# A change to a kernel

A Trainium2 kernel in Tile for eight cores. Each change is traced through the code before it is run; then its result is given, and at the end why.

## The inputs

From the reference program:

~~~python
D_MODEL = 1024
BATCH = 1
SEQ = 1024
DEPTH = 1
CHUNK = 64
N_META = 16
DN_HEADS = 8
DN_DK = 128
DN_DV = 256
DN_CONV = 4
DN_QK = DN_HEADS * DN_DK
DN_V = DN_HEADS * DN_DV
SB_HEADS = 8
SB_DH = 128
SB_W = SB_HEADS * SB_DH
SB_BLOCK = 128
D_FF = -(-8 * D_MODEL // (3 * 256)) * 256
PROJ_WIDTH = 2 * DN_QK + 2 * DN_V + 2 * DN_HEADS + 3 * SB_W + 2 * D_MODEL
RMS_EPS = 1e-6
L2_EPS = 1e-6
kernel_name = 'hybrid_gdn_stickbreak_block'
_drawn_inputs = setup_float32
def setup_float32(seed: int = 0) -> dict:
    key = jax.random.key(0)
    ks = jax.random.split(key, 20)
    f32 = jnp.float32
    def nrm(k, shape, fan_in):
        return jax.random.normal(k, shape, f32) * (fan_in ** -0.5)
    def gain(k, n):
        return 1.0 + 0.02 * jax.random.normal(k, (DEPTH, n), f32)
    dt = jnp.exp(jax.random.uniform(ks[7], (DEPTH, DN_HEADS), f32) * (math.log(0.1) - math.log(1e-3)) + math.log(1e-3))
    return {
        'x': jax.random.normal(ks[0], (BATCH, SEQ, D_MODEL), f32),
        'meta_tokens': jax.random.normal(ks[1], (N_META, D_MODEL), f32),
        'norm_mix_gain': gain(ks[2], D_MODEL),
        'w_in': nrm(ks[3], (DEPTH, D_MODEL, PROJ_WIDTH), D_MODEL),
        'conv_q': nrm(ks[4], (DEPTH, DN_CONV, DN_QK), DN_CONV),
        'conv_k': nrm(ks[5], (DEPTH, DN_CONV, DN_QK), DN_CONV),
        'conv_v': nrm(ks[6], (DEPTH, DN_CONV, DN_V), DN_CONV),
        'dn_a_log': jnp.log(jax.random.uniform(ks[8], (DEPTH, DN_HEADS), f32, 1.0, 16.0)),
        'dn_dt_bias': dt + jnp.log(-jnp.expm1(-dt)),
        'dn_out_norm_gain': gain(ks[9], DN_DV),
        'sb_q_norm_gain': gain(ks[10], SB_DH),
        'sb_k_norm_gain': gain(ks[11], SB_DH),
        'w_branch_dn': nrm(ks[12], (DEPTH, DN_V, D_MODEL), DN_V),
        'w_branch_sb': nrm(ks[13], (DEPTH, SB_W, D_MODEL), SB_W),
        'w_out': nrm(ks[14], (DEPTH, D_MODEL, D_MODEL), D_MODEL),
        'norm_ffn_gain': gain(ks[15], D_MODEL),
        'w_ffn_in': nrm(ks[16], (DEPTH, D_MODEL, 2 * D_FF), D_MODEL),
        'w_ffn_out': nrm(ks[17], (DEPTH, D_FF, D_MODEL), D_FF),
    }
def setup_float32(seed=0):
    import zlib
    import numpy as np
    out = dict(_drawn_inputs(seed))
    spreads = {}
    factors = {'norm_mix_gain': 3.92,
     'dn_out_norm_gain': 8.0,
     'sb_q_norm_gain': 24.999,
     'sb_k_norm_gain': 25.452,
     'norm_ffn_gain': 12.824}
    for name, (base, spread) in spreads.items():
        noise = np.random.default_rng([zlib.crc32(name.encode()), seed]).standard_normal(out[name].shape)
        drawn = base * np.exp(spread * noise) if base else spread * noise
        out[name] = __import__('jax').numpy.asarray(drawn.astype(out[name].dtype))
    for name, factor in factors.items():
        out[name] = (out[name] * factor).astype(out[name].dtype)
    return out
def setup_inputs():
    return {k: jnp.asarray(v).astype(jnp.bfloat16) for k, v in setup_float32(0).items()}
~~~

## The kernel

This version passes the check below.

~~~python
from contextlib import ExitStack
import numpy as np
import ml_dtypes
import concourse.bass as bass
from concourse.bass import opposite_side
import concourse.tile as tile
from concourse import mybir
from concourse.kernels.custom_comms.mesh import tile_mesh_alltoall_device, tile_mesh_allgather_device
BF = mybir.dt.bfloat16
F32 = mybir.dt.float32
AF = mybir.ActivationFunctionType
OP = mybir.AluOpType
GROUPS = [list(range(8))]
EIGHT = ("core_a", "core_b", "hbm")
P = 128
NC = 9
T = NC * P
PAD = 112
EPS = 1e-6
NEG = -1e30
O_DQ, O_DK, O_DV, O_DZ, O_AB, O_SQ, O_SK, O_SV, O_GD, O_GS = 0, 1024, 2048, 4096, 6144, 6160, 7184, 8208, 9232, 10256
W_Q, W_K, W_V, W_SQ, W_Z, W_SK, W_SV, W_A, W_B, W_N = 0, 128, 256, 512, 640, 896, 1024, 1152, 1153, 1154
D_FF = 2816
def input_shard_spec():
    return {
        "conv_q": (None, None, EIGHT),
        "conv_k": (None, None, EIGHT),
        "conv_v": (None, None, EIGHT),
        "dn_a_log": (None, EIGHT),
        "dn_dt_bias": (None, EIGHT),
    }
def _tables():
    r = np.arange(P)
    j, i = r[:, None], r[None, :]
    t = [
        (j == i).astype(np.float32),
        (j <= i).astype(np.float32),
        np.where(j < i, 0.0, NEG),
        np.where(j <= i, 0.0, NEG),
        np.where(i < j, 0.0, NEG),
    ]
    for lv in range(7):
        b = 1 << lv
        same = (j // (2 * b)) == (i // (2 * b))
        t.append(-1.0 * (same & ((j // b) % 2 == 0) & ((i // b) % 2 == 1)))
    return np.concatenate(t, axis=1).astype(ml_dtypes.bfloat16)
R_MIX, R_FFN, R_DNG, R_SBQ, R_SBK, R_CQ, R_CK, R_CV, R_N = 0, 8, 16, 18, 19, 20, 24, 28, 36
def flat(ap):
    return ap.rearrange("p a b -> p (a b)")
def kernel(tc, ins, outs):
    nc = tc.nc
    out = outs[0]
    pid_s = nc.sync.partition_id()
    pid_p = nc.gpsimd.partition_id()
    table = nc.inline_tensor(_tables())
    NT = 12
    right = opposite_side(nc.default_side)
    with (
        tc.sbuf_pool(name="const", bufs=1) as cst,
        tc.sbuf_pool(name="exch", bufs=1) as exch,
        tc.psum_pool(name="dn", bufs=4) as dnp,
        tc.psum_pool(name="fl", bufs=2) as flp,
        tc.psum_pool(name="tp", bufs=2) as tpp,
        nc.allow_non_contiguous_dma(reason="small columns"),
        nc.allow_low_precision(reason="bf16 compute"),
    ):
        def DN():
            return dnp.tile([P, 512], F32, name="psd", tag="dn")
        def FL():
            return flp.tile([P, 512], F32, name="psf", tag="fl")
        def TP():
            return tpp.tile([P, 8, P], BF, name="pst", tag="tp")
        send_d = exch.tile([P, 8, 256], BF, name="send_d")
        recv_d = exch.tile([P, 8, 256], BF, name="recv_d")
        send_s = exch.tile([P, 8, P], BF, name="send_s")
        recv_s = exch.tile([P, 8, P], BF, name="recv_s")
        sgt = exch.tile([P, 16, P], BF, name="sgt")
        tab = cst.tile([P, NT, P], BF, name="tab")
        id32 = cst.tile([P, P], F32, name="id32")
        tri32 = cst.tile([P, P], F32, name="tri32")
        ones32 = cst.tile([P, P], F32, name="ones32")
        onesb = cst.tile([P, P], BF, name="onesb")
        rowsb = cst.tile([P, P], BF, name="rowsb")
        gf = cst.tile([P, R_N], F32, name="gf")
        dec = cst.tile([P, 2], BF, name="dec")
        decf = cst.tile([P, 2], F32, name="decf")
        negA = cst.tile([P, 1], F32, name="negA")
        sgain = cst.tile([P, 1], F32, name="sgain")
        ident = tab[:, 0, :]
        st = ExitStack()
        p1 = st.enter_context(tc.sbuf_pool(name="p1", bufs=1))
        pS = st.enter_context(tc.sbuf_pool(name="pS", bufs=1))
        stE = ExitStack()
        pE = stE.enter_context(tc.sbuf_pool(name="pE", bufs=1))
        stG = ExitStack()
        pG = stG.enter_context(tc.sbuf_pool(name="pG", bufs=1, side=right))
        stA = ExitStack()
        pA = stA.enter_context(tc.sbuf_pool(name="pA", bufs=1, side=right))
        def gunit(name):
            return pG.tile([P, 8, 1024], BF, name=name, tag="wG", bufs=2)
        win = ins["w_in"][0].rearrange("(k p) c -> p k c", p=P)
        xr = ins["x"][0].rearrange("(n p) d -> p n d", p=P)
        hnT = pA.tile([P, 8, T], BF, name="hnT")
        Wh = pA.tile([P, 8, W_N], BF, name="Wh")
        wab = pA.tile([P, 8, 16], BF, name="wab")
        xm = pA.tile([P, 1024], BF, name="xm")
        xall = gunit("xall")
        mhalf = cst.tile([P, 8], F32, name="mhalf")
        nc.vector.memset(mhalf[:], -0.5)
        def rsq(dst, src):
            nc.gpsimd.tensor_scalar_add(dst, src, EPS)
            nc.gpsimd.tensor_tensor(dst, dst, mhalf[:, 0:dst.shape[-1]], OP.pow)
        nc.scalar.preload_act_table(AF.Silu)
        nc.vector.memset(rowsb[:], 0.0)
        nc.vector.memset(xm[:], 0.0)
        nc.scalar.dma_start(out=flat(tab[:]), in_=table[:, :])
        for h0, h1 in ((0, 1), (1, 2), (2, 4), (4, 6), (6, 8)):
            nc.sync.dma_start(out=xall[:, h0:h1, :], in_=xr[:, h0:h1, :])
            if h0 == 1:
                nc.sync.dma_start(out=xm[PAD:, :], in_=ins["meta_tokens"][:, :])
        for r0, n, name in ((R_MIX, 8, "norm_mix_gain"), (R_DNG, 2, "dn_out_norm_gain"), (R_SBQ, 1, "sb_q_norm_gain"),
                            (R_SBK, 1, "sb_k_norm_gain"), (R_FFN, 8, "norm_ffn_gain")):
            eng = nc.scalar if r0 == R_MIX else nc.gpsimd
            eng.dma_start(out=rowsb[r0:r0 + n, :], in_=ins[name][0].rearrange("(k p) -> k p", p=P))
        nc.scalar.dma_start(out=rowsb[R_CQ:R_CQ + 4, :], in_=ins["conv_q"][0])
        nc.scalar.dma_start(out=rowsb[R_CK:R_CK + 4, :], in_=ins["conv_k"][0])
        for v in range(2):
            nc.scalar.dma_start(out=rowsb[R_CV + 4 * v:R_CV + 4 * v + 4, :], in_=ins["conv_v"][0][:, v * P:(v + 1) * P])
        nc.gpsimd.dma_start(out=dec[:, 0:1], in_=ins["dn_a_log"][:, :].to_broadcast([P, 1]))
        nc.gpsimd.dma_start(out=dec[:, 1:2], in_=ins["dn_dt_bias"][:, :].to_broadcast([P, 1]))
        def wload(dst, off, w):
            nc.sync.dma_start(out=Wh[:, :, dst:dst + w], in_=win[:, :, bass.ds(pid_s * w + off, w)])
        wload(W_K, O_DK, P)
        wload(W_Q, O_DQ, P)
        nc.sync.dma_start(out=wab[:], in_=win[:, :, O_AB:O_AB + 16])
        wload(W_V, O_DV, 256)
        wgd = gunit("wgd")
        nc.sync.dma_start(out=wgd[:], in_=win[:, :, O_GD:O_GD + 1024])
        wload(W_SQ, O_SQ, P)
        wload(W_SK, O_SK, P)
        wload(W_Z, O_DZ, 256)
        wload(W_SV, O_SV, P)
        wgs = gunit("wgs")
        nc.sync.dma_start(out=wgs[:], in_=win[:, :, O_GS:O_GS + 1024])
        nc.vector.memset(ones32[:], 1.0)
        nc.vector.memset(onesb[:], 1.0)
        nc.vector.tensor_copy(id32[:], tab[:, 0, :])
        nc.vector.tensor_copy(tri32[:], tab[:, 1, :])
        pr = TP()
        nc.tensor.transpose(pr[:, 0, :], rowsb[:], ident)
        nc.vector.tensor_copy(gf[:], pr[:, 0, 0:R_N])
        nc.vector.tensor_copy(decf[:], dec[:])
        nc.vector.tensor_mul(sgain[:], gf[:, R_SBQ:R_SBQ + 1], gf[:, R_SBK:R_SBK + 1])
        nc.gpsimd.tensor_copy(Wh[:, :, W_A:W_A + 1], wab[:, :, bass.ds(pid_p, 1)])
        nc.gpsimd.tensor_copy(Wh[:, :, W_B:W_B + 1], wab[:, :, bass.ds(pid_p + 8, 1)])
        ssq = p1.tile([P, NC], F32, name="ssq")
        rstd = p1.tile([P, NC], F32, name="rstd")
        gmix = gf[:, R_MIX:R_MIX + 8].unsqueeze(2).to_broadcast([P, 8, P])
        for n in (1, 2, 0, 3, 4, 5, 6, 7, 8):
            xt = xm[:] if n == 0 else xall[:, n - 1, :]
            junk = pA.tile([P, 1024], BF, name="junk", tag="junk", bufs=2)
            nc.scalar.activation(junk[:], xt, AF.Square, scale=1.0 / 32.0, accum_out=ssq[:, n:n + 1])
            rsq(rstd[:, n:n + 1], ssq[:, n:n + 1])
            xs = pA.tile([P, 1024], BF, name="xs", tag="xs", bufs=2)
            if n in (4, 6, 8):
                nc.scalar.activation(xs[:], xt, AF.Copy, scale=rstd[:, n:n + 1])
            else:
                nc.vector.tensor_scalar(xs[:], xt, rstd[:, n:n + 1], None, OP.mult)
            pt = TP()
            for k in range(8):
                nc.tensor.transpose(pt[:, k, :], xs[:, k * P:(k + 1) * P], ident)
            nc.vector.tensor_tensor(hnT[:, :, n * P:(n + 1) * P], pt[:], gmix, OP.mult)
        own = cst.tile([P, 8, P], BF, name="own")
        nc.gpsimd.tensor_copy(own[:], hnT[:, :, bass.ds(pid_p * P + P, P)])
        PIECES = ((PAD, P), (P, 5 * P), (5 * P, T))
        def proj(ps, woff, lo, hi):
            for k in range(8):
                nc.tensor.matmul(ps[:, 0:hi - lo], lhsT=Wh[:, k, woff:woff + P], rhs=hnT[:, k, lo:hi], start=(k == 0), stop=(k == 7))
        pre = pE.tile([P, 4, T], BF, name="pre")
        nc.gpsimd.memset(pre[:, :, 0:PAD], 0.0)
        kq = p1.tile([P, NC, 2, P], BF, name="kq")
        vT = p1.tile([P, 2, T], BF, name="vT", tag="t4608")
        nc.gpsimd.memset(kq[:, 0, :, :], 0.0)
        nc.gpsimd.memset(vT[:, :, 0:PAD], 0.0)
        def conv(ps, a, lo, hi):
            for j in range(4):
                nc.tensor.matmul(ps[:, 0:hi - lo], lhsT=diagw[:, a, j, :], rhs=pre[:, a, lo - 3 + j:hi - 3 + j], start=(j == 0), stop=(j == 3))
        diagw = pE.tile([P, 4, 4, P], BF, name="diagw")
        for a, r0 in ((1, R_CK), (0, R_CQ), (2, R_CV), (3, R_CV + 4)):
            for b in range(4):
                nc.vector.tensor_scalar(diagw[:, a, b, :], ident, gf[:, r0 + b:r0 + b + 1], None, OP.mult)
        for pi, (lo, hi) in enumerate(PIECES):
            for a, woff in ((1, W_K), (0, W_Q)):
                ps = DN()
                proj(ps, woff, lo, hi)
                if a == 1:
                    nc.vector.tensor_copy(pre[:, a, lo:hi], ps[:, 0:hi - lo])
                else:
                    nc.scalar.copy(pre[:, a, lo:hi], ps[:, 0:hi - lo])
        psab = FL()
        ab = p1.tile([P, 2, NC], F32, name="ab")
        for c in range(NC):
            for k in range(8):
                nc.tensor.matmul(psab[:, 2 * c:2 * c + 2], lhsT=hnT[:, k, c * P:(c + 1) * P], rhs=Wh[:, k, W_A:W_A + 2], start=(k == 0), stop=(k == 7), skip_group_check=True)
        nc.vector.tensor_copy(ab[:], psab[:, 0:2 * NC].rearrange("p (c t) -> p t c", t=2))
        sqkq = pE.tile([P, NC, 2, P], BF, name="sqkq")
        for pi, (lo, hi) in enumerate(PIECES):
            for a in (1, 0):
                if a == 0 and pi == 0:
                    continue
                ps = DN()
                conv(ps, a, lo, hi)
                s = 1 - a
                if pi == 0:
                    silu = nc.scalar.activation(kq[:, 0, s, PAD:], ps[:, 0:hi - lo], AF.Silu)
                else:
                    c0 = lo // P
                    silu = nc.scalar.activation(kq[:, c0:c0 + 4, s, :], ps[:].rearrange("p (c t) -> p c t", t=P), AF.Silu)
            c0, c1 = (0, 1) if pi == 0 else (lo // P, lo // P + 4)
            nc.vector.tensor_tensor(sqkq[:, c0:c1, :, :], kq[:, c0:c1, :, :], kq[:, c0:c1, :, :], OP.mult)
        pss = DN()
        for c in range(NC):
            for s in range(2):
                nc.tensor.matmul(pss[:, 16 * s + c:16 * s + c + 1], lhsT=sqkq[:, c, s, :], rhs=onesb[:, 0:1], start=True, stop=True, skip_group_check=True)
        lnr = p1.tile([P, 2, NC], F32, name="lnr")
        sp = p1.tile([P, 2, NC], F32, name="sp")
        spa = p1.tile([P, 2, NC], F32, name="spa")
        nc.vector.tensor_scalar(ab[:, 0, :], ab[:, 0, :], decf[:, 1:2], None, OP.add)
        nc.vector.tensor_scalar_mul(ab[:, 1, :], ab[:, 1, :], -1.0)
        nc.vector.scalar_tensor_tensor(spa[:], ab[:], -1.0, ab[:], OP.mult, OP.min)
        with tc.issue_after(silu.ins):
            pre_t = nc.scalar.preload_act_table_set("natural_log_exp_and_others")
        with tc.issue_after(pre_t.ins):
            nc.scalar.activation(negA[:], decf[:, 0:1], AF.Exp)
            nc.scalar.activation(spa[:], spa[:], AF.Exp)
            nc.scalar.activation(spa[:], spa[:], AF.Ln, bias=1.0)
            nc.vector.tensor_scalar_add(lnr[:], pss[:, 0:32].rearrange("p (s c) -> p s c", s=2)[:, :, 0:NC], EPS)
            nc.scalar.activation(lnr[:], lnr[:], AF.Ln)
        nc.vector.tensor_scalar_mul(negA[:], negA[:], -1.0)
        nc.vector.scalar_tensor_tensor(sp[:], ab[:], 0.0, spa[:], OP.max, OP.add)
        g = p1.tile([P, NC], F32, name="g")
        nc.vector.tensor_scalar(g[:], sp[:, 0, :], negA[:, 0:1], None, OP.mult)
        psg = DN()
        nc.tensor.matmul(psg[:, 0:NC], lhsT=tri32[:], rhs=g[:], start=True, stop=True, skip_group_check=True)
        nc.tensor.matmul(psg[:, 16:16 + NC], lhsT=ones32[:], rhs=g[:], start=True, stop=True, skip_group_check=True)
        cols = p1.tile([P, 6, NC], F32, name="cols")
        ecol = p1.tile([P, 6, NC], F32, name="ecol")
        gc = p1.tile([P, NC], F32, name="gc")
        nc.vector.tensor_copy(gc[:], psg[:, 0:NC])
        nc.vector.tensor_copy(cols[:, 2, :], psg[:, 16:16 + NC])
        nc.vector.tensor_scalar_mul(cols[:, 4, :], sp[:, 1, :], -1.0)
        nc.vector.tensor_scalar_mul(lnr[:], lnr[:], -0.5)
        nc.vector.tensor_sub(cols[:, 5, :], lnr[:, 0, :], gc[:])
        nc.vector.tensor_add(cols[:, 0, :], gc[:], lnr[:, 0, :])
        nc.vector.tensor_add(cols[:, 0, :], cols[:, 0, :], cols[:, 4, :])
        nc.vector.scalar_tensor_tensor(cols[:, 1, :], gc[:], -0.5 * float(np.log(128.0)), lnr[:, 1, :], OP.add, OP.add)
        nc.vector.tensor_add(cols[:, 3, :], cols[:, 5, :], cols[:, 2, :])
        LA = p1.tile([P, NC, 2, P], BF, name="LA")
        for c in range(NC):
            psb = DN()
            nc.tensor.matmul(psb[:, 0:256], lhsT=ident, rhs=flat(tab[:, 2:4, :]), start=True, stop=False, skip_group_check=True)
            for s in range(2):
                nc.tensor.matmul(psb[:, s * P:(s + 1) * P], lhsT=cols[:, s, c:c + 1].to_broadcast([P, P]), rhs=id32[:], start=False, stop=(s == 1), skip_group_check=True)
            D = pA.tile([P, 256], F32, name="D", tag="D", bufs=2)
            d_last = nc.scalar.activation(D[:], psb[:, 0:256], AF.Exp, bias=cols[:, 5, c:c + 1])
            psk = DN()
            nc.tensor.matmul(psk[:, 0:256], lhsT=kq[:, c, 0, :], rhs=flat(kq[:, c, :, :]), start=True, stop=True)
            nc.vector.tensor_mul(flat(LA[:, c, :, :]), psk[:, 0:256], D[:])
        with tc.issue_after(d_last.ins):
            d_last = nc.scalar.activation(ecol[:, 0:5, :], cols[:, 0:5, :], AF.Exp)
        nc.vector.tensor_scalar_mul(ecol[:, 0, :], ecol[:, 0, :], -1.0)
        G3 = ((0, 3), (3, 6), (6, 9))
        Xt = p1.tile([P, NC, P], BF, name="Xt", tag="t2304")
        X = [Xt[:, c0:c1, :] for (c0, c1) in G3]
        Y = [p1.tile([P, 3, P], BF, name=f"Y{i}") for i in range(3)]
        def um(gi, lv):
            c0 = G3[gi][0]
            t = pA.tile([P, 3, P], BF, name="UM", tag=f"UM{gi}", bufs=(1, 2, 2)[gi])
            if gi >= 1:
                for q in range(3):
                    nc.gpsimd.tensor_mul(t[:, q, :], LA[:, c0 + q, 0, :], tab[:, 5 + lv, :])
            else:
                nc.vector.tensor_tensor(t[:], LA[:, c0:c0 + 3, 0, :], tab[:, 5 + lv:6 + lv, :].to_broadcast([P, 3, P]), OP.mult)
            return t
        def mm3(lhs, rhs, add=None):
            ps = DN()
            if add is not None:
                nc.tensor.matmul(ps[:, 0:384], lhsT=ident, rhs=flat(add), start=True, stop=False, skip_group_check=True)
                for q in range(3):
                    nc.tensor.matmul(ps[:, q * P:(q + 1) * P], lhsT=lhs[:, q, :], rhs=rhs[:, q, :], start=False, stop=(q == 2), skip_group_check=True)
                return ps
            for q in range(3):
                nc.tensor.matmul(ps[:, q * P:(q + 1) * P], lhsT=lhs[:, q, :], rhs=rhs if rhs is ident else rhs[:, q, :], start=True, stop=True, skip_group_check=True)
            return ps
        i3 = tab[:, 0:1, :].to_broadcast([P, 3, P])
        for gi in range(3):
            u0 = um(gi, 0)
            ps = mm3(u0, ident)
            nc.vector.tensor_tensor(X[gi], ps[:, 0:384].rearrange("p (a b) -> p a b", b=P), i3, OP.add)
            nc.vector.tensor_tensor(Y[gi][:], u0[:], i3, OP.add)
        for lv in range(1, 7):
            for gi in range(3):
                ul = um(gi, lv)
                ps = mm3(ul, X[gi])
                Pm = pA.tile([P, 3, P], BF, name="Pm", tag=f"Pm{gi}")
                nc.scalar.copy(flat(Pm[:]), ps[:, 0:384])
                psy = mm3(Pm, Y[gi])
                if lv < 6:
                    psx = mm3(Y[gi], Pm, X[gi] if gi == 2 else None)
                nc.vector.tensor_add(flat(Y[gi][:]), psy[:, 0:384], flat(Y[gi][:]))
                if lv < 6 and gi == 2:
                    nc.scalar.copy(flat(X[gi]), psx[:, 0:384])
                elif lv < 6:
                    nc.vector.tensor_add(flat(X[gi]), psx[:, 0:384], flat(X[gi]))
        Yf = [Y[c // 3][:, c % 3, :] for c in range(NC)]
        zs = pS.tile([P, 8, 256], BF, name="zs")
        vsb = pS.tile([P, NC, P], BF, name="vsb")
        qs = pS.tile([P, T], BF, name="qs")
        ks = pS.tile([P, T], BF, name="ks")
        kss = p1.tile([P, NC], F32, name="kss")
        rk = p1.tile([P, NC], F32, name="rk")
        rq = p1.tile([P, NC], F32, name="rq")
        for (lo, hi) in PIECES[1:]:
            ps = FL()
            proj(ps, W_SQ, lo, hi)
            sqq = pA.tile([P, 512], BF, name="sqq", tag="sqq", bufs=1)
            nc.scalar.activation(sqq[:], ps[:], AF.Square, scale=float(128.0 ** -0.5))
            nc.scalar.activation(qs[:, lo:hi], ps[:], AF.Copy, scale=sgain[:, 0:1])
            psr = FL()
            for cc in range(4):
                nc.tensor.matmul(psr[:, cc:cc + 1], lhsT=sqq[:, cc * P:(cc + 1) * P], rhs=onesb[:, 0:1], start=True, stop=True, skip_group_check=True)
            c0 = lo // P
            nc.vector.tensor_copy(rq[:, c0:c0 + 4], psr[:, 0:4])
            rsq(rq[:, c0:c0 + 4], rq[:, c0:c0 + 4])
            nc.vector.tensor_scalar_mul(rq[:, c0:c0 + 4], rq[:, c0:c0 + 4], -float(128.0 ** -0.5))
        for c in range(NC):
            ps = FL()
            w0 = 256 if c == 0 else 0
            if c == 0:
                for k in range(8):
                    nc.tensor.matmul(ps[:, 256:384], lhsT=hnT[:, k, 0:P], rhs=Wh[:, k, W_SK:W_SK + P], start=(k == 0), stop=(k == 7), skip_group_check=True)
                for k in range(8):
                    nc.tensor.matmul(ps[:, 384:512], lhsT=hnT[:, k, 0:P], rhs=Wh[:, k, W_SV:W_SV + P], start=(k == 0), stop=(k == 7), skip_group_check=True)
            else:
                for k in range(8):
                    nc.tensor.matmul(ps[:], lhsT=hnT[:, k, c * P:(c + 1) * P], rhs=Wh[:, k, W_Z:W_Z + 512], start=(k == 0), stop=(k == 7))
            jk = pA.tile([P, P], BF, name="jks", tag="jks", bufs=2)
            nc.scalar.activation(jk[:], ps[:, 256:384], AF.Square, scale=float(128.0 ** -0.5), accum_out=kss[:, c:c + 1])
            ktok = pA.tile([P, P], F32, name="ktok", tag="ktok", bufs=2)
            nc.scalar.copy(ktok[:], ps[:, 256:384])
            nc.scalar.copy(vsb[:, c, :], ps[:, 384:512])
            if c > 0:
                nc.scalar.copy(zs[:, c - 1, :], ps[:, 0:256])
            rsq(rk[:, c:c + 1], kss[:, c:c + 1])
            ksn = pA.tile([P, P], BF, name="ksn", tag="ksn", bufs=2)
            nc.scalar.activation(ksn[:], ktok[:], AF.Copy, scale=rk[:, c:c + 1])
            pt = TP()
            nc.tensor.transpose(pt[:, 0, :], ksn[:], ident)
            nc.scalar.copy(ks[:, c * P:(c + 1) * P], pt[:, 0, :])
        with tc.issue_after(d_last.ins):
            for h in range(2):
                zg = pA.tile([P, 4, 256], BF, name="zg", tag="zg")
                nc.scalar.activation(zg[:], zs[:, 4 * h:4 * h + 4, :], AF.Sigmoid)
                nc.vector.tensor_mul(zs[:, 4 * h:4 * h + 4, :], zs[:, 4 * h:4 * h + 4, :], zg[:])
        wsbt = pS.tile([P, 2, T], BF, name="wsbt")
        wsb = [wsbt[:, q, :] for q in range(2)]
        for q in range(2):
            nc.gpsimd.memset(wsb[q][:, 0:PAD], 0.0)
        def sb_weights(i):
            nb = i + 2
            width = nb * P - PAD
            npc = (width + 511) // 512
            per = (nb + npc - 1) // npc
            keep = pS.tile([P, T + 1], F32, name="keep", tag="keep", bufs=2)
            hib = nb
            while hib > 0:
                lob = max(0, hib - per)
                lo, hi = max(lob * P, PAD), hib * P
                psz = FL()
                nc.tensor.matmul(psz[:, 0:hi - lo], lhsT=qs[:, (i + 1) * P:(i + 2) * P], rhs=ks[:, lo:hi], start=True, stop=True)
                if hib == nb:
                    nc.tensor.matmul(psz[:, hi - lo - P:hi - lo], lhsT=ident, rhs=tab[:, 4, :], start=False, stop=True, skip_group_check=True)
                with tc.issue_after(d_last.ins):
                    nc.scalar.activation(keep[:, lo:hi], psz[:, 0:hi - lo], AF.Sigmoid, scale=rq[:, i + 1:i + 2])
                hib = lob
            hi = nb * P
            nc.gpsimd.memset(keep[:, hi:hi + 1], 1.0)
            rev = keep[:, PAD:hi][:, ::-1]
            nc.vector.tensor_tensor_scan(rev, rev, rev, 1.0, OP.mult, OP.bypass)
            nc.gpsimd.tensor_sub(wsb[i % 2][:, PAD:hi], keep[:, PAD + 1:hi + 1], keep[:, PAD:hi])
        def sb_values(i):
            nb = i + 2
            w = wsb[i % 2]
            wtt = pS.tile([P, NC, P], BF, name="wtt", tag="wtt", bufs=2)
            for b0 in range(0, nb, 8):
                b1 = min(nb, b0 + 8)
                pt = TP()
                for b in range(b0, b1):
                    nc.tensor.transpose(pt[:, b - b0, :], w[:, b * P:(b + 1) * P], ident)
                if i % 2:
                    nc.scalar.copy(wtt[:, b0:b1, :], pt[:, 0:b1 - b0, :])
                else:
                    nc.vector.tensor_copy(wtt[:, b0:b1, :], pt[:, 0:b1 - b0, :])
            pso = FL()
            for b in range(nb):
                nc.tensor.matmul(pso[:, 0:P], lhsT=vsb[:, b, :], rhs=wtt[:, b, :], start=(b == 0), stop=(b == nb - 1))
            nc.scalar.copy(send_s[:, i, :], pso[:, 0:P])
        sb_order = (0, 7, 6, 5, 4, 3, 2, 1)
        sb_units = [(sb_weights, sb_order[0])]
        for n in range(1, 8):
            sb_units += [(sb_weights, sb_order[n]), (sb_values, sb_order[n - 1])]
        sb_units += [(sb_values, sb_order[7])]
        def sb_step(n=1):
            for _ in range(n):
                if sb_units:
                    f, i = sb_units.pop(0)
                    f(i)
        def v_proj(a, woff, lo, hi):
            ps = FL()
            proj(ps, woff, lo, hi)
            nc.scalar.copy(pre[:, a, lo:hi], ps[:, 0:hi - lo])
        def v_conv(a, lo, hi):
            ps = FL()
            conv(ps, a, lo, hi)
            sv_ = pA.tile([P, 512], F32, name="sv_", tag="sv_", bufs=2)
            with tc.issue_after(d_last.ins):
                nc.scalar.activation(sv_[:, 0:hi - lo], ps[:, 0:hi - lo], AF.Sigmoid)
            nc.vector.tensor_mul(vT[:, a - 2, lo:hi], ps[:, 0:hi - lo], sv_[:, 0:hi - lo])
        for (lo, hi) in PIECES:
            for a, woff in ((2, W_V), (3, W_V + P)):
                v_proj(a, woff, lo, hi)
                if hi > P:
                    sb_step()
        for (lo, hi) in PIECES:
            for a in (2, 3):
                v_conv(a, lo, hi)
                if hi > P and a == 2:
                    sb_step()
        stE.close()
        pL = st.enter_context(tc.sbuf_pool(name="pL", bufs=1, reuse_waits="tile"))
        rot = st.enter_context(tc.sbuf_pool(name="rot", bufs=2, reuse_waits="tile"))
        stA.close()
        st2 = ExitStack()
        W2 = st2.enter_context(tc.sbuf_pool(name="W2", bufs=1, side=right, reuse_waits="tile"))
        def unit(t, pieces):
            for dst, src in pieces:
                nc.sync.dma_start(out=t[:, 0:dst[0], dst[1]:dst[2]], in_=src)
            return t
        def w2(name):
            return W2.tile([P, 8, 1024], BF, name=name, tag=name)
        wbd_src = ins["w_branch_dn"][0].rearrange("(k p) c -> p k c", p=P)
        wfi_src = ins["w_ffn_in"][0].rearrange("(k p) c -> p k c", p=P)
        wfo_src = ins["w_ffn_out"][0].rearrange("(k p) c -> p k c", p=P)
        ALL = (8, 0, 1024)
        FCH = [(512 * u, min(512, D_FF - 512 * u)) for u in range(6)]
        def wfi_unit(t, u):
            f0, fw = FCH[u]
            return unit(t, [((8, 0, fw), wfi_src[:, :, f0:f0 + fw]), ((8, 512, 512 + fw), wfi_src[:, :, D_FF + f0:D_FF + f0 + fw])])
        wbd = [unit(w2(f"wbd{h}"), [(ALL, wbd_src[:, 8 * h:8 * h + 8, :])]) for h in range(2)]
        wbs = unit(w2("wbs"), [(ALL, ins["w_branch_sb"][0].rearrange("(k p) c -> p k c", p=P))])
        wo = unit(w2("wo"), [(ALL, ins["w_out"][0].rearrange("(k p) c -> p k c", p=P))])
        wfi = [wfi_unit(gunit(f"wfi{u}"), u) for u in range(2)]
        vk = pL.tile([P, NC, 384], BF, name="vk")
        kd = pL.tile([P, NC, P], BF, name="kd")
        uw = pL.tile([P, NC, 384], BF, name="uw")
        wT = pL.tile([P, NC, P], BF, name="wT")
        GT = pL.tile([P, NC, P], BF, name="GT")
        S32 = pL.tile([P, 256], F32, name="S32")
        Sb = pL.tile([P, NC, 256], BF, name="Sb")
        oall = pL.tile([P, 8, 256], F32, name="oall")
        oss = p1.tile([P, 8], F32, name="oss")
        ors = p1.tile([P, 8], F32, name="ors")
        def e_t(c):
            pt = TP()
            nc.tensor.transpose(pt[:, 0, :], kq[:, c, 0, :], ident)
            nc.tensor.transpose(pt[:, 1, :], vT[:, 0, c * P:(c + 1) * P], ident)
            nc.tensor.transpose(pt[:, 2, :], vT[:, 1, c * P:(c + 1) * P], ident)
            nc.scalar.activation(vk[:, c, 256:384], pt[:, 0, :], AF.Copy, scale=ecol[:, 0, c:c + 1])
            nc.vector.tensor_scalar(vk[:, c, 0:256], flat(pt[:, 1:3, :]), ecol[:, 4, c:c + 1], None, OP.mult)
            nc.vector.tensor_scalar(kd[:, c, :], pt[:, 0, :], ecol[:, 3, c:c + 1], None, OP.mult)
        def e_u(c):
            if c < NC - 1:
                ps = DN()
                nc.tensor.matmul(ps[:, 0:384], lhsT=Yf[c], rhs=vk[:, c, :], start=True, stop=True)
                nc.scalar.copy(uw[:, c, :], ps[:, 0:384])
        def e_g(c):
            if c > 0:
                ps = DN()
                nc.tensor.matmul(ps[:, 0:P], lhsT=vk[:, c, 256:384], rhs=Yf[c], start=True, stop=True, skip_group_check=True)
                if c < NC - 1:
                    nc.tensor.matmul(ps[:, P:2 * P], lhsT=uw[:, c, 256:384], rhs=kd[:, c, :], start=True, stop=True, skip_group_check=True)
                    nc.vector.tensor_copy(GT[:, c, :], ps[:, P:2 * P])
                nc.scalar.copy(wT[:, c, :], ps[:, 0:P])
        def e_s(c):
            if c > NC - 2:
                return
            ps = DN()
            nc.tensor.matmul(ps[:, 0:256], lhsT=kd[:, c, :], rhs=uw[:, c, 0:256], start=True, stop=(c == 0))
            if c == 0:
                nc.vector.tensor_copy(Sb[:, 1, :], ps[:, 0:256])
                nc.vector.tensor_copy(S32[:], ps[:, 0:256])
            else:
                nc.tensor.matmul(ps[:, 0:256], lhsT=GT[:, c, :], rhs=Sb[:, c, :], start=False, stop=True)
                nc.vector.scalar_tensor_tensor(Sb[:, c + 1, :], S32[:], ecol[:, 2, c:c + 1], ps[:, 0:256], OP.mult, OP.add)
                if c < NC - 2:
                    nc.vector.scalar_tensor_tensor(S32[:], S32[:], ecol[:, 2, c:c + 1], ps[:, 0:256], OP.mult, OP.add)
        vns, o1s = {}, {}
        def e_oa(c):
            ps = DN()
            nc.tensor.matmul(ps[:, 0:256], lhsT=Yf[c], rhs=vk[:, c, 0:256], start=True, stop=False, skip_group_check=True)
            nc.tensor.matmul(ps[:, 0:256], lhsT=wT[:, c, :], rhs=Sb[:, c, :], start=False, stop=True, skip_group_check=True)
            nc.tensor.matmul(ps[:, 256:512], lhsT=kq[:, c, 1, :], rhs=Sb[:, c, :], start=True, stop=True, skip_group_check=True)
            vns[c] = rot.tile([P, 256], BF, name="vn", tag="vn")
            nc.vector.tensor_copy(vns[c][:], ps[:, 0:256])
            o1s[c] = rot.tile([P, 256], F32, name="o1", tag="o1")
            nc.scalar.activation(o1s[c][:], ps[:, 256:512], AF.Copy, scale=ecol[:, 1, c:c + 1])
        def e_ob(c):
            ps2 = DN()
            nc.tensor.matmul(ps2[:, 0:256], lhsT=LA[:, c, 1, :], rhs=vns[c][:], start=True, stop=True)
            nc.vector.tensor_add(oall[:, c - 1, :], ps2[:, 0:256], o1s[c][:])
            jk = rot.tile([P, 256], BF, name="jk", tag="jk")
            nc.scalar.activation(jk[:], oall[:, c - 1, :], AF.Square, scale=1.0 / 16.0, accum_out=oss[:, c - 1:c])
            rsq(ors[:, c - 1:c], oss[:, c - 1:c])
        def e_oc(c):
            c = c - 1
            og = rot.tile([P, 256], BF, name="og", tag="og")
            nc.vector.scalar_tensor_tensor(og[:], oall[:, c, :], ors[:, c:c + 1], zs[:, c, :], OP.mult, OP.mult)
            pt = TP()
            for v in range(2):
                nc.tensor.transpose(pt[:, v, :], og[:, v * P:(v + 1) * P], ident)
            for v in range(2):
                nc.scalar.activation(send_d[:, c, v * P:(v + 1) * P], pt[:, v, :], AF.Copy, scale=gf[:, R_DNG + v:R_DNG + v + 1])
        stages = ((e_t, 0, 0), (e_u, 1, 0), (e_g, 2, 0), (e_s, 3, 0), (e_oa, 4, 1), (e_ob, 5, 1), (e_oc, 7, 1))
        for t in range(NC + 7):
            for f, lag, first in stages:
                if first <= t - lag < NC:
                    f(t - lag)
            sb_step()
        sb_step(16)
        tile_mesh_alltoall_device(tc, recv_d[:], send_d[:], replica_groups=GROUPS)
        tile_mesh_alltoall_device(tc, recv_s[:], send_s[:], replica_groups=GROUPS)
        with tc.issue_after(d_last.ins):
            for gi, wg in enumerate((wgd, wgs)):
                for m4 in range(2):
                    ps = FL()
                    for m in range(4):
                        mc = m4 * 4 + m
                        for k in range(8):
                            nc.tensor.matmul(ps[:, m * P:(m + 1) * P], lhsT=wg[:, k, mc * P:(mc + 1) * P], rhs=own[:, k, :], start=(k == 0), stop=(k == 7), skip_group_check=True)
                    nc.scalar.activation(sgt[:, gi * 8 + m4 * 4:gi * 8 + m4 * 4 + 4, :], ps[:].rearrange("p (a b) -> p a b", b=P), AF.Sigmoid)
        st.close()
        with (
            tc.sbuf_pool(name="p2", bufs=1, reuse_waits="tile") as p2,
            tc.sbuf_pool(name="rot2", bufs=1, reuse_waits="tile") as rot2,
        ):
            xown = p2.tile([P, 1024], BF, name="xown")
            nc.sync.dma_start(out=xown[:], in_=ins["x"][0, bass.ds(pid_s * P, P), :])
            wfi += [wfi_unit(p2.tile([P, 8, 1024], BF, name=f"wfi{u}"), u) for u in range(2, 4)]
            wfi += [wfi_unit(W2.tile([P, 8, 1024], BF, name=f"wfi{u}", tag=("wbd1", "wbs")[u - 4]), u) for u in range(4, 6)]
            wfo = []
            for u in range(3):
                n = min(8, 22 - 8 * u)
                t = p2.tile([P, 8, 1024], BF, name=f"wfo{u}") if u < 2 else W2.tile([P, 8, 1024], BF, name="wfo2", tag="wo")
                wfo.append(unit(t, [((n, 0, 1024), wfo_src[:, 8 * u:8 * u + n, :])]))
            mT = p2.tile([P, 8, P], BF, name="mT")
            t1 = [None, None]
            for m4 in range(2):
                psd = DN()
                for m in range(4):
                    mc = m4 * 4 + m
                    for kk in range(16):
                        nc.tensor.matmul(psd[:, m * P:(m + 1) * P], lhsT=wbd[kk // 8][:, kk % 8, mc * P:(mc + 1) * P],
                                         rhs=recv_d[:, kk // 2, (kk % 2) * P:(kk % 2 + 1) * P], start=(kk == 0), stop=(kk == 15))
                t1[m4] = rot2.tile([P, 512], F32, name="t1", tag="t1", bufs=2)
                nc.vector.tensor_mul(t1[m4][:], psd[:], flat(sgt[:, m4 * 4:m4 * 4 + 4, :]))
            for m4 in range(2):
                pse = DN()
                for m in range(4):
                    mc = m4 * 4 + m
                    for kk in range(8):
                        nc.tensor.matmul(pse[:, m * P:(m + 1) * P], lhsT=wbs[:, kk, mc * P:(mc + 1) * P],
                                         rhs=recv_s[:, kk, :], start=(kk == 0), stop=(kk == 7))
                t2 = rot2.tile([P, 512], F32, name="t2", tag="sg")
                nc.vector.tensor_mul(t2[:], pse[:], flat(sgt[:, 8 + m4 * 4:12 + m4 * 4, :]))
                nc.vector.tensor_add(flat(mT[:, m4 * 4:m4 * 4 + 4, :]), t1[m4][:], t2[:])
            hres = p2.tile([P, 1024], F32, name="hres")
            hn2 = p2.tile([P, 1024], BF, name="hn2")
            hss = p2.tile([P, 2], F32, name="hss")
            hr = p2.tile([P, 1], F32, name="hr")
            for n2 in range(2):
                psh = DN()
                for k in range(8):
                    nc.tensor.matmul(psh[:], lhsT=mT[:, k, :], rhs=wo[:, k, n2 * 512:(n2 + 1) * 512], start=(k == 0), stop=(k == 7))
                nc.vector.tensor_add(hres[:, n2 * 512:(n2 + 1) * 512], psh[:], xown[:, n2 * 512:(n2 + 1) * 512])
                nc.scalar.activation(hn2[:, n2 * 512:(n2 + 1) * 512], hres[:, n2 * 512:(n2 + 1) * 512], AF.Square, scale=1.0 / 32.0, accum_out=hss[:, n2:n2 + 1])
            nc.vector.tensor_add(hr[:], hss[:, 0:1], hss[:, 1:2])
            rsq(hr[:], hr[:])
            nc.vector.tensor_scalar(hn2[:], hres[:], hr[:, 0:1], None, OP.mult)
            pt = TP()
            for k in range(8):
                nc.tensor.transpose(pt[:, k, :], hn2[:, k * P:(k + 1) * P], ident)
            h2T = p2.tile([P, 8, P], BF, name="h2T")
            nc.vector.tensor_tensor(h2T[:], pt[:], gf[:, R_FFN:R_FFN + 8].unsqueeze(2).to_broadcast([P, 8, P]), OP.mult)
            act = p2.tile([P, 22, P], BF, name="act")
            for u, (f0, fw) in enumerate(FCH):
                nf = fw // P
                psa = DN()
                psu = DN()
                for f in range(nf):
                    for k in range(8):
                        nc.tensor.matmul(psa[:, f * P:(f + 1) * P], lhsT=wfi[u][:, k, f * P:(f + 1) * P], rhs=h2T[:, k, :], start=(k == 0), stop=(k == 7))
                for f in range(nf):
                    for k in range(8):
                        nc.tensor.matmul(psu[:, f * P:(f + 1) * P], lhsT=wfi[u][:, k, 512 + f * P:512 + (f + 1) * P], rhs=h2T[:, k, :], start=(k == 0), stop=(k == 7))
                sg = rot2.tile([P, 512], F32, name="sg", tag="sg")
                nc.scalar.activation(sg[:, 0:fw], psa[:, 0:fw], AF.Silu)
                nc.vector.tensor_mul(flat(act[:, 4 * u:4 * u + nf, :]), psu[:, 0:fw], sg[:, 0:fw])
            res = rot2.tile([P, 2, 512], BF, name="res", tag="t1", bufs=2)
            every = W2.tile([P, 2, 8, 512], BF, name="every", tag="wbd0")
            for n2 in range(2):
                acc = FL()
                for kf in range(22):
                    nc.tensor.matmul(acc[:], lhsT=act[:, kf, :], rhs=wfo[kf // 8][:, kf % 8, n2 * 512:(n2 + 1) * 512], start=(kf == 0), stop=(kf == 21))
                nc.vector.tensor_add(res[:, n2, :], acc[:], hres[:, n2 * 512:(n2 + 1) * 512])
                tile_mesh_allgather_device(tc, every[:, n2, :, :], res[:, n2, :], "R p f -> S p R f", replica_groups=GROUPS)
                nc.sync.dma_start(out=out[0].rearrange("(r p) (n f) -> p n r f", p=P, f=512)[:, n2, :, :], in_=every[:, n2, :, :])
        st2.close()
        stG.close()
~~~

## The check

Each version is built for the chip and then run in the instruction-level simulator with its race detector on. The run must end, and the outputs must be finite and agree with the reference within bounds. A version can fail by a data race, a semaphore race, a deadlock, NaN or inf, wrong values, a read of memory that it has not written, or a refusal by the build. The simulator fills memory that was never written with NaN and refuses most reads of bytes that still belong to an earlier tile. Tile gives a tile its slot at its first write; tiles of one tag take their slots in the order in which the code first writes them, while other ready work may be reordered; a deadlock over slots is found when the kernel is built.

## Change 1, to the kernel above

~~~diff
--- before.py
+++ after.py
@@ -70,10 +70,8 @@
             return flp.tile([P, 512], F32, name="psf", tag="fl")
         def TP():
             return tpp.tile([P, 8, P], BF, name="pst", tag="tp")
-        send_d = exch.tile([P, 8, 256], BF, name="send_d")
-        recv_d = exch.tile([P, 8, 256], BF, name="recv_d")
-        send_s = exch.tile([P, 8, P], BF, name="send_s")
-        recv_s = exch.tile([P, 8, P], BF, name="recv_s")
+        send = exch.tile([P, 8, 384], BF, name="send")
+        recv = exch.tile([P, 8, 384], BF, name="recv")
         sgt = exch.tile([P, 16, P], BF, name="sgt")
         tab = cst.tile([P, NT, P], BF, name="tab")
         id32 = cst.tile([P, P], F32, name="id32")
@@ -357,10 +355,16 @@
             pt = TP()
             nc.tensor.transpose(pt[:, 0, :], ksn[:], ident)
             nc.scalar.copy(ks[:, c * P:(c + 1) * P], pt[:, 0, :])
+        gdn = pA.tile([P, 256], BF, name="gdn")
+        psg = FL()
+        for v in range(2):
+            nc.tensor.matmul(psg[:, v * P:(v + 1) * P], lhsT=gf[:, R_DNG + v:R_DNG + v + 1].to_broadcast([P, P]), rhs=id32[:], start=True, stop=True, skip_group_check=True)
+        nc.scalar.copy(gdn[:], psg[:, 0:256])
         with tc.issue_after(d_last.ins):
             for h in range(2):
                 zg = pA.tile([P, 4, 256], BF, name="zg", tag="zg")
                 nc.scalar.activation(zg[:], zs[:, 4 * h:4 * h + 4, :], AF.Sigmoid)
+                nc.vector.tensor_mul(zg[:], zg[:], gdn[:].unsqueeze(1).to_broadcast([P, 4, 256]))
                 nc.vector.tensor_mul(zs[:, 4 * h:4 * h + 4, :], zs[:, 4 * h:4 * h + 4, :], zg[:])
         wsbt = pS.tile([P, 2, T], BF, name="wsbt")
         wsb = [wsbt[:, q, :] for q in range(2)]
@@ -404,7 +408,7 @@
             pso = FL()
             for b in range(nb):
                 nc.tensor.matmul(pso[:, 0:P], lhsT=vsb[:, b, :], rhs=wtt[:, b, :], start=(b == 0), stop=(b == nb - 1))
-            nc.scalar.copy(send_s[:, i, :], pso[:, 0:P])
+            nc.scalar.copy(send[:, i, 256:384], pso[:, 0:P])
         sb_order = (0, 7, 6, 5, 4, 3, 2, 1)
         sb_units = [(sb_weights, sb_order[0])]
         for n in range(1, 8):
@@ -416,11 +420,11 @@
                     f, i = sb_units.pop(0)
                     f(i)
         def v_proj(a, woff, lo, hi):
-            ps = FL()
+            ps = DN()
             proj(ps, woff, lo, hi)
             nc.scalar.copy(pre[:, a, lo:hi], ps[:, 0:hi - lo])
         def v_conv(a, lo, hi):
-            ps = FL()
+            ps = DN()
             conv(ps, a, lo, hi)
             sv_ = pA.tile([P, 512], F32, name="sv_", tag="sv_", bufs=2)
             with tc.issue_after(d_last.ins):
@@ -475,7 +479,7 @@
             nc.tensor.transpose(pt[:, 0, :], kq[:, c, 0, :], ident)
             nc.tensor.transpose(pt[:, 1, :], vT[:, 0, c * P:(c + 1) * P], ident)
             nc.tensor.transpose(pt[:, 2, :], vT[:, 1, c * P:(c + 1) * P], ident)
-            nc.scalar.activation(vk[:, c, 256:384], pt[:, 0, :], AF.Copy, scale=ecol[:, 0, c:c + 1])
+            nc.vector.tensor_scalar(vk[:, c, 256:384], pt[:, 0, :], ecol[:, 0, c:c + 1], None, OP.mult)
             nc.vector.tensor_scalar(vk[:, c, 0:256], flat(pt[:, 1:3, :]), ecol[:, 4, c:c + 1], None, OP.mult)
             nc.vector.tensor_scalar(kd[:, c, :], pt[:, 0, :], ecol[:, 3, c:c + 1], None, OP.mult)
         def e_u(c):
@@ -511,7 +515,7 @@
             nc.tensor.matmul(ps[:, 0:256], lhsT=wT[:, c, :], rhs=Sb[:, c, :], start=False, stop=True, skip_group_check=True)
             nc.tensor.matmul(ps[:, 256:512], lhsT=kq[:, c, 1, :], rhs=Sb[:, c, :], start=True, stop=True, skip_group_check=True)
             vns[c] = rot.tile([P, 256], BF, name="vn", tag="vn")
-            nc.vector.tensor_copy(vns[c][:], ps[:, 0:256])
+            nc.scalar.copy(vns[c][:], ps[:, 0:256])
             o1s[c] = rot.tile([P, 256], F32, name="o1", tag="o1")
             nc.scalar.activation(o1s[c][:], ps[:, 256:512], AF.Copy, scale=ecol[:, 1, c:c + 1])
         def e_ob(c):
@@ -524,30 +528,30 @@
         def e_oc(c):
             c = c - 1
             og = rot.tile([P, 256], BF, name="og", tag="og")
-            nc.vector.scalar_tensor_tensor(og[:], oall[:, c, :], ors[:, c:c + 1], zs[:, c, :], OP.mult, OP.mult)
+            nc.gpsimd.scalar_tensor_tensor(og[:], oall[:, c, :], ors[:, c:c + 1], zs[:, c, :], OP.mult, OP.mult)
             pt = TP()
             for v in range(2):
                 nc.tensor.transpose(pt[:, v, :], og[:, v * P:(v + 1) * P], ident)
-            for v in range(2):
-                nc.scalar.activation(send_d[:, c, v * P:(v + 1) * P], pt[:, v, :], AF.Copy, scale=gf[:, R_DNG + v:R_DNG + v + 1])
+            nc.scalar.copy(send[:, c, 0:256], flat(pt[:, 0:2, :]))
+        def gate_step(gi, m4):
+            wg = (wgd, wgs)[gi]
+            ps = FL()
+            for m in range(4):
+                mc = m4 * 4 + m
+                for k in range(8):
+                    nc.tensor.matmul(ps[:, m * P:(m + 1) * P], lhsT=wg[:, k, mc * P:(mc + 1) * P], rhs=own[:, k, :], start=(k == 0), stop=(k == 7), skip_group_check=True)
+            with tc.issue_after(d_last.ins):
+                nc.scalar.activation(sgt[:, gi * 8 + m4 * 4:gi * 8 + m4 * 4 + 4, :], ps[:].rearrange("p (a b) -> p a b", b=P), AF.Sigmoid)
         stages = ((e_t, 0, 0), (e_u, 1, 0), (e_g, 2, 0), (e_s, 3, 0), (e_oa, 4, 1), (e_ob, 5, 1), (e_oc, 7, 1))
         for t in range(NC + 7):
             for f, lag, first in stages:
                 if first <= t - lag < NC:
                     f(t - lag)
             sb_step()
+            if t in (1, 3, 5, 7):
+                gate_step((t - 1) // 4, ((t - 1) // 2) % 2)
         sb_step(16)
-        tile_mesh_alltoall_device(tc, recv_d[:], send_d[:], replica_groups=GROUPS)
-        tile_mesh_alltoall_device(tc, recv_s[:], send_s[:], replica_groups=GROUPS)
-        with tc.issue_after(d_last.ins):
-            for gi, wg in enumerate((wgd, wgs)):
-                for m4 in range(2):
-                    ps = FL()
-                    for m in range(4):
-                        mc = m4 * 4 + m
-                        for k in range(8):
-                            nc.tensor.matmul(ps[:, m * P:(m + 1) * P], lhsT=wg[:, k, mc * P:(mc + 1) * P], rhs=own[:, k, :], start=(k == 0), stop=(k == 7), skip_group_check=True)
-                    nc.scalar.activation(sgt[:, gi * 8 + m4 * 4:gi * 8 + m4 * 4 + 4, :], ps[:].rearrange("p (a b) -> p a b", b=P), AF.Sigmoid)
+        tile_mesh_alltoall_device(tc, recv[:], send[:], replica_groups=GROUPS)
         st.close()
         with (
             tc.sbuf_pool(name="p2", bufs=1, reuse_waits="tile") as p2,
@@ -555,7 +559,11 @@
         ):
             xown = p2.tile([P, 1024], BF, name="xown")
             nc.sync.dma_start(out=xown[:], in_=ins["x"][0, bass.ds(pid_s * P, P), :])
-            wfi += [wfi_unit(p2.tile([P, 8, 1024], BF, name=f"wfi{u}"), u) for u in range(2, 4)]
+            for u in range(2, 4):
+                t = p2.tile([P, 8, 1024], BF, name=f"wfi{u}")
+                nc.vector.tensor_copy(t[:, 0, 0:1], recv[:, 0, 0:1])
+                nc.vector.tensor_copy(t[:, 0, 512:513], recv[:, 0, 0:1])
+                wfi.append(wfi_unit(t, u))
             wfi += [wfi_unit(W2.tile([P, 8, 1024], BF, name=f"wfi{u}", tag=("wbd1", "wbs")[u - 4]), u) for u in range(4, 6)]
             wfo = []
             for u in range(3):
@@ -570,7 +578,7 @@
                     mc = m4 * 4 + m
                     for kk in range(16):
                         nc.tensor.matmul(psd[:, m * P:(m + 1) * P], lhsT=wbd[kk // 8][:, kk % 8, mc * P:(mc + 1) * P],
-                                         rhs=recv_d[:, kk // 2, (kk % 2) * P:(kk % 2 + 1) * P], start=(kk == 0), stop=(kk == 15))
+                                         rhs=recv[:, kk // 2, (kk % 2) * P:(kk % 2 + 1) * P], start=(kk == 0), stop=(kk == 15))
                 t1[m4] = rot2.tile([P, 512], F32, name="t1", tag="t1", bufs=2)
                 nc.vector.tensor_mul(t1[m4][:], psd[:], flat(sgt[:, m4 * 4:m4 * 4 + 4, :]))
             for m4 in range(2):
@@ -579,28 +587,34 @@
                     mc = m4 * 4 + m
                     for kk in range(8):
                         nc.tensor.matmul(pse[:, m * P:(m + 1) * P], lhsT=wbs[:, kk, mc * P:(mc + 1) * P],
-                                         rhs=recv_s[:, kk, :], start=(kk == 0), stop=(kk == 7))
+                                         rhs=recv[:, kk, 256:384], start=(kk == 0), stop=(kk == 7))
                 t2 = rot2.tile([P, 512], F32, name="t2", tag="sg")
                 nc.vector.tensor_mul(t2[:], pse[:], flat(sgt[:, 8 + m4 * 4:12 + m4 * 4, :]))
                 nc.vector.tensor_add(flat(mT[:, m4 * 4:m4 * 4 + 4, :]), t1[m4][:], t2[:])
             hres = p2.tile([P, 1024], F32, name="hres")
-            hn2 = p2.tile([P, 1024], BF, name="hn2")
+            hb = p2.tile([P, 1024], BF, name="hb")
             hss = p2.tile([P, 2], F32, name="hss")
             hr = p2.tile([P, 1], F32, name="hr")
+            h2T = p2.tile([P, 8, P], BF, name="h2T")
             for n2 in range(2):
+                sl = slice(n2 * 512, (n2 + 1) * 512)
                 psh = DN()
                 for k in range(8):
-                    nc.tensor.matmul(psh[:], lhsT=mT[:, k, :], rhs=wo[:, k, n2 * 512:(n2 + 1) * 512], start=(k == 0), stop=(k == 7))
-                nc.vector.tensor_add(hres[:, n2 * 512:(n2 + 1) * 512], psh[:], xown[:, n2 * 512:(n2 + 1) * 512])
-                nc.scalar.activation(hn2[:, n2 * 512:(n2 + 1) * 512], hres[:, n2 * 512:(n2 + 1) * 512], AF.Square, scale=1.0 / 32.0, accum_out=hss[:, n2:n2 + 1])
+                    nc.tensor.matmul(psh[:], lhsT=mT[:, k, :], rhs=wo[:, k, sl], start=(k == 0), stop=(k == 7))
+                nc.vector.tensor_add(hb[:, sl], psh[:], xown[:, sl])
+                nc.vector.tensor_add(hres[:, sl], psh[:], xown[:, sl])
+                jk = rot2.tile([P, 512], BF, name="jk2", tag="t1", bufs=2)
+                nc.scalar.activation(jk[:], hres[:, sl], AF.Square, scale=1.0 / 32.0, accum_out=hss[:, n2:n2 + 1])
+                pt = TP()
+                for k in range(4):
+                    nc.tensor.transpose(pt[:, k, :], hb[:, (n2 * 4 + k) * P:(n2 * 4 + k + 1) * P], ident)
+                nc.vector.tensor_tensor(h2T[:, n2 * 4:n2 * 4 + 4, :], pt[:, 0:4, :], gf[:, R_FFN + 4 * n2:R_FFN + 4 * n2 + 4].unsqueeze(2).to_broadcast([P, 4, P]), OP.mult)
             nc.vector.tensor_add(hr[:], hss[:, 0:1], hss[:, 1:2])
             rsq(hr[:], hr[:])
-            nc.vector.tensor_scalar(hn2[:], hres[:], hr[:, 0:1], None, OP.mult)
-            pt = TP()
-            for k in range(8):
-                nc.tensor.transpose(pt[:, k, :], hn2[:, k * P:(k + 1) * P], ident)
-            h2T = p2.tile([P, 8, P], BF, name="h2T")
-            nc.vector.tensor_tensor(h2T[:], pt[:], gf[:, R_FFN:R_FFN + 8].unsqueeze(2).to_broadcast([P, 8, P]), OP.mult)
+            psr = FL()
+            nc.tensor.matmul(psr[:, 0:P], lhsT=hr[:].to_broadcast([P, P]), rhs=id32[:], start=True, stop=True)
+            rb = p2.tile([P, P], F32, name="rb")
+            nc.scalar.copy(rb[:], psr[:, 0:P])
             act = p2.tile([P, 22, P], BF, name="act")
             for u, (f0, fw) in enumerate(FCH):
                 nf = fw // P
@@ -613,7 +627,11 @@
                     for k in range(8):
                         nc.tensor.matmul(psu[:, f * P:(f + 1) * P], lhsT=wfi[u][:, k, 512 + f * P:512 + (f + 1) * P], rhs=h2T[:, k, :], start=(k == 0), stop=(k == 7))
                 sg = rot2.tile([P, 512], F32, name="sg", tag="sg")
-                nc.scalar.activation(sg[:, 0:fw], psa[:, 0:fw], AF.Silu)
+                sg3 = sg[:, 0:fw].rearrange("p (a b) -> p a b", b=P)
+                rbb = rb[:].unsqueeze(1).to_broadcast([P, nf, P])
+                nc.vector.tensor_tensor(sg3, psa[:, 0:fw].rearrange("p (a b) -> p a b", b=P), rbb, OP.mult)
+                nc.scalar.activation(sg[:, 0:fw], sg[:, 0:fw], AF.Silu)
+                nc.gpsimd.tensor_tensor(sg3, sg3, rbb, OP.mult)
                 nc.vector.tensor_mul(flat(act[:, 4 * u:4 * u + nf, :]), psu[:, 0:fw], sg[:, 0:fw])
             res = rot2.tile([P, 2, 512], BF, name="res", tag="t1", bufs=2)
             every = W2.tile([P, 2, 8, 512], BF, name="every", tag="wbd0")
~~~

### Trace

1. The hunks, in the diff's order.
 - `send_d/recv_d/send_s/recv_s` become `send`, `recv` of [P, 8, 384] BF in `exch`.
 - `gdn` [P,256] is new in `pA`, filled from `psg = FL()`. It is multiplied into `zg`, and so into `zs`.
 - `sb_values` writes `send[:, i, 256:384]`.
 - `v_proj` and `v_conv` move from tag `fl` to tag `dn`.
 - `e_t` writes the third part of `vk` on VectorE. `e_oa` copies `vn` on ScalarE. `e_oc` builds `og` on GpSimd and sends with one plain copy.
 - The gates become `gate_step`, run at t = 1, 3, 5, 7. One all-to-all remains.
 - `wfi2` and `wfi3` first receive two single-column copies from `recv`.
 - Readers use `recv[:, ..., 0:256]` and `recv[:, kk, 256:384]`.
 - `hn2` is replaced by unnormalised `hb`. `h2T` is written in halves, `jk2` uses tag `t1`, `rb` is new, and the FFN loop applies `rb` before and after Silu.

2. Exchange layout. Old bytes are 2·4096 + 2·2048 = 12288 and new bytes are 2·6144 = 12288. Block c gets 0:256 from `e_oc(c+1)`, where c runs 0..7, and 256:384 from `sb_values(i)`, where i covers 0..7 through `sb_order`. Every byte of `send` is written before the all-to-all, provided all the sb units run. There are 1+14+1 = 16 units. The v_proj loop takes 4 and the v_conv loop takes 2. The stage loop has 16 trips, so the remaining 10 go, the last at t=9. The readers use kk=0: `recv[:,0,0:128]`, kk=5: `recv[:,2,128:256]`, kk=15: `recv[:,7,128:256]`, and the branch part at 256:384. The widths match. The helper's body is not printed. It takes [P,8,n] views as before, with n now 384, and nothing printed makes that width illegal.

3. `gdn`. `lhsT=gf[:, R_DNG+v:...].to_broadcast([P,P])`, `rhs=id32`: out[m,n] = Σk gf[k]·id[k,n] = gf[n, R_DNG+v]. Column v·128+n of `gdn` therefore holds gain v·128+n on every partition. That is the token-major form of the old per-partition scale after the transpose. Both operands are F32, and the output is one bank at 256 columns. Does rebinding `psg` disturb the earlier DN tile of that name? Its last reads, the copies into `gc` and `cols[:,2,:]`, precede it in the code. `zs` is multiplied by `zg` once per half, so the gain is applied once. `e_oc` indeed drops the old scale. The additional bf16 rounding of sigmoid·gain is about 2^-9 relative. `gdn` costs 512 bytes in `pA` and its last reader precedes `stA.close()`.

4. `v_proj`/`v_conv` on DN. Could the four `dn` slots form a cycle? The preceding DN tiles are the mm3 results, which drain into `Y`, `X`, `Pm` without needing v tiles. A v_proj tile drains by a ScalarE copy into `pre[:, 2 or 3]`, and a v_conv tile by the sigmoid plus the VectorE product into `vT`. The later DN tiles (`e_u` first) come after them in code order. The interleaved sb units hold only FL and TP. No edge runs backward, so the order is acyclic.

5. Stage engines. `vk[:, c, 256:384]` reads `pt` (PSUM, bf16) and `ecol` (SBUF) on VectorE: one PSUM tensor input, which is allowed. The `vn` copy and the `o1` activation are both ScalarE reads of one bank, ordered after the matmuls by Tile. `e_oc` on GpSimd reads `oall`, `ors`, `zs` and writes `og`, all in SBUF, so the rule in the Trainium skill's PSUM page that GpSimd cannot touch PSUM is kept. Is `scalar_tensor_tensor` an operation GpSimd can take? The Trainium skill does not say it is refused, and it has plain per-partition operands; some risk stays. `ors` is written by GpSimd itself on the same partitions, while `oall` and `zs` come from VectorE; the dependences are tracked. `flat(pt[:,0:2,:])` is 256 columns, matching `send[:, c, 0:256]`.

6. `gate_step`. Indices: t=1 → (0,0), t=3 → (0,1), t=5 → (1,0), t=7 → (1,1). All 16 blocks of `sgt` are written. Tag `wG` has two slots with write order xall, wgd, wgs, wfi0, wfi1. `wfi0` needs the release of `wgd`, whose readers come after the `wfi0` line in the code. Does that lock? The gate matmuls need only `wgd`, `own` and an FL slot, none of which waits for `wfi0`. `wgs` loads once `xall` is finished and its DMA precedes those of `W2` in the code. Each FL slot drains by its Sigmoid after `d_last`, already issued in code order. The gates stand earlier than before, so these releases only come sooner.

7. `wfi2`, `wfi3`. The VectorE copies to column 0 and column 512 of row 0 are first writes, so the slot is taken there. The DMAs then cover 0:512 and 512:1024 for all eight k, and `fw`=512 for u=2,3, so both placeholder elements are overwritten. The overlap is a write-after-write that Tile orders. Could VectorE block the all-to-all by waiting on `recv`? Every VectorE instruction feeding `send` precedes it in code and does not depend on it. The sync queue holds `xown` and later weight loads behind it, and nothing needed to produce `recv` lies there among the printed lines.

8. The late normalisation. `hb` is written fully per half before its four transposes: n2=0 takes columns 0..511, n2=1 takes 512..1023. `pt[:,0:4]` feeds `h2T[:, 4·n2 : 4·n2+4]` with gains R_FFN+4·n2; all eight k are filled. `hr` broadcast against `id32` gives rb[m,n] = hr[n], the token along the free axis, which is the axis of `psa` columns inside each 128 block. The FFN yields silu(a·r)·r·u, equal to silu(a·r)·(u·r). The last unit has fw=256, nf=2, and `sg3`, `rbb` shrink accordingly. VectorE's multiply has one PSUM input; the GpSimd product is entirely SBUF. Values of `hb` without normalisation only scale, so bf16 relative error is unchanged in kind.

9. Tags. `t1` with two slots: t1[0], t1[1], jk2, jk2, res. The first two are consumed by the `mT` adds before psh can finish. `jk2` is written only by ScalarE. `sg` has one slot: t2 twice, then sg six times, each drained before the next. FL order is gates, psr, acc, acc.

10. Space after `st.close()`, close to the limit, at 32-byte padding. exch: 12288+4096 = 16384. cst: 3072+1536+512+160+160+2048 = 7488. W2 = 65536, pG = 32768. p2: 2048+32768+32768+2048+4096+2048+64+2048+5632+512 = 84032. rot2: 4096+2048 = 6144. Sum 212352. The Trainium skill's SBUF page gives about 208 KiB usable, so about 500 bytes remain after `rb` takes 512. It fits, narrowly.

11. Weighing. No fault was found. The riskiest new access is VectorE's placeholder write into `wfi2/3`; it closes with `t[:, 0:dst[0], dst[1]:dst[2]]`, which rewrites both columns. Remaining risks are a build refusal (the GpSimd three-operand instruction or the margin of about 500 bytes) and the unseen exchange helper at width 384. The forecast is a pass.

Verdict before the run: it passes the check (chance of passing: 81 in 100).

### Result

The version was refused by the build.

~~~text
ValueError: I-1975: Engine Pool is invalid for TensorScalarPtr instruction. Must be DVE. A scalar_tensor_tensor runs only on the Vector engine (DVE), and the compiler refuses the program. Use nc.vector.scalar_tensor_tensor
~~~

## Trying a fix

The message says that a `scalar_tensor_tensor` becomes a TensorScalarPtr instruction that engine Pool may not run, and that it must be DVE. Step 5 of the trace raised this as a risk but let it stand. The only call of that kind on GpSimd is in `e_oc`, where the change moved the product of `oall`, `ors` and `zs` into `og` from `nc.vector` to `nc.gpsimd`. Every other printed `scalar_tensor_tensor`, in `spa`, `sp`, `cols`, `e_s`, is already on `nc.vector`. The new GpSimd product with `rbb` is a two-input `tensor_tensor`, a form that `rsq` already uses there. The repair puts `og` on VectorE. Splitting it on GpSimd would still need a multiply by the per-partition column `ors`, possibly the same refused kind. The gain folded into `zs` and the single copy to `send` stay.

~~~diff
--- before.py
+++ after.py
@@ -529,5 +529,5 @@
             c = c - 1
             og = rot.tile([P, 256], BF, name="og", tag="og")
-            nc.gpsimd.scalar_tensor_tensor(og[:], oall[:, c, :], ors[:, c:c + 1], zs[:, c, :], OP.mult, OP.mult)
+            nc.vector.scalar_tensor_tensor(og[:], oall[:, c, :], ors[:, c:c + 1], zs[:, c, :], OP.mult, OP.mult)
             pt = TP()
             for v in range(2):
~~~

The patched line is the one the passing kernel had, with the same operands, so the refusal should go. Its inputs are all earlier in the code, and no tile is added: the space after `st.close()` remains 212352 bytes of about 208 KiB. A hidden second fault could still lie in the margin of about 500 bytes, the exchange at width 384 or the placeholder writes into `wfi2` and `wfi3`. None shows on recount, so a pass is likely. Chance of passing: 84 in 100.

The patched version passed the check.

The run confirms that the build accepts the kernel with `og` computed on `nc.vector` and that it passes the check; the patched version was not run on a chip. The patch cures the fault and gives up only the move of this one product to GpSimd. That a split on GpSimd would be "possibly the same refused kind" is a guess that no printed run tested. No other printed line needs the same mend.

## Why change 1 failed

The rule that decides the case comes from the message: this fused operation is taken by the Vector engine alone. The refusal is by engine and operation, so operands all in SBUF do not help, and no memory, semaphore or value is involved. In the kernel before the change the same line of `e_oc` stood on `nc.vector`, and that engine was what protected it.

On a chip. The build refuses this version, so no program exists and nothing reaches a chip.

The trace in hindsight. Step 5 went wrong. It asked "Is `scalar_tensor_tensor` an operation GpSimd can take?" and let the line stand because it "has plain per-partition operands; some risk stays". Where the operands lie and what form they have does not settle whether an engine takes the operation. Step 11 listed the instruction as a possible build refusal but still forecast a pass.

The printed code gave a strong hint: every `scalar_tensor_tensor` in the passing kernel is on `nc.vector`, while its `nc.gpsimd` arithmetic uses separate forms, such as `tensor_scalar_add`, `tensor_tensor`, `tensor_sub` and `tensor_mul`. That pattern is a hint, not a proof.

Step 9 has a smaller slip. Its `fl` order "gates, psr, acc, acc" omits the tiles of the sb units interleaved with the gates up to t=9. The patched version passed with that interleaving in place. The space sum of 212352 bytes in step 10 recounts correctly.

To carry over. When a change moves an instruction from `nc.vector` to `nc.gpsimd`, check that the Pool engine accepts that very operation, besides where its operands lie. A fused `scalar_tensor_tensor` is refused there.
